# A change to a kernel

A Trainium2 kernel in raw Bass. Each change is traced through the code before it is run; then its result is given, and at the end why.

## The inputs

From the reference program:

~~~python
D_MODEL = 1024
BATCH = 1
SEQ = 1024
DEPTH = 1
DEC_BATCH = 8
DEC_SEQ = 4
PAST_LEN = 256
PAGE_SIZE = 128
HEAD_DIM = 64
W_FOX = D_MODEL // 4
W_NSA = D_MODEL // 4
W_HG = D_MODEL // 2
H_FOX = W_FOX // HEAD_DIM
H_NSA = W_NSA // HEAD_DIM
DK_HG = 128
DV_HG = 128
H_HG = W_HG // DV_HG
N_NSA_BRANCH_KV = 6
P_IN = 3 * W_FOX + H_FOX + W_NSA + N_NSA_BRANCH_KV * HEAD_DIM + 3 * H_NSA + 2 * H_HG * DK_HG + 2 * W_HG
Q_BLOCK = 128
FOX_FGATE_BIAS = 4.0
CMP_LEN = 32
CMP_STRIDE = 16
CMP_HIDDEN = 128
SLC_LEN = 64
SLC_TOPN = 16
N_LOCAL_FORCED = 2
WINDOW = 512
N_BUCKETS = 32
MAX_DIST = 128
HG_CHUNK = 64
N_EXPERTS = 16
N_GROUPS = 4
E_PER_GROUP = N_EXPERTS // N_GROUPS
TOPK = 2
D_EXPERT = 256
ALPHA = (2 * DEPTH) ** 0.25
BETA = (8 * DEPTH) ** -0.25
EPS = 1e-5
NEG = -1e30
BIG = 1e30
TINY = 1e-30
F32 = jnp.float32
kernel_name = 'hybrid_fox_nsa_hgrn2_grouped_moe_step'
~~~

The reference program's inputs, by name, type and shape:

~~~text
x_prompt: float32 [1, 1024, 1024]
x_sample: float32 [8, 4, 1024]
cache_fox_kv: float32 [1, 20, 128, 2, 4, 64]
cache_fox_logf: float32 [1, 20, 128, 4]
cache_nsa_kv: float32 [1, 20, 128, 4, 64]
state_nsa_win: float32 [1, 8, 256, 2, 64]
state_hgrn: float32 [1, 8, 4, 128, 128]
page_table: int32 [8, 2]
ln_in_g: float32 [1024]
ln_in_b: float32 [1024]
w_in: float32 [1, 1024, 3472]
b_in: float32 [1, 3472]
hg_lb_logits: float32 [1, 512]
hg_norm_g: float32 [1, 128]
nsa_cmp_w1: float32 [1, 2, 32, 64, 128]
nsa_cmp_w2: float32 [1, 2, 128, 64]
nsa_cmp_pe: float32 [1, 2, 32, 64]
rel_bias_table: float32 [32, 4]
w_out: float32 [1, 1024, 1024]
ln1_g: float32 [1, 1024]
ln1_b: float32 [1, 1024]
router_w: float32 [1024, 16]
router_bias: float32 [16]
exp_w1: float32 [1, 16, 1024, 256]
exp_w3: float32 [1, 16, 1024, 256]
exp_w2: float32 [1, 16, 256, 1024]
ln2_g: float32 [1, 1024]
ln2_b: float32 [1, 1024]
~~~

## The kernel

This version passes the check below. Parts that the changes do not touch are left out, as marked.

~~~python
import math
from contextlib import ExitStack
import numpy as np
import concourse.bass as bass
from concourse import mybir
F32 = mybir.dt.float32
I32 = mybir.dt.int32
ALU = mybir.AluOpType
ACT = mybir.ActivationFunctionType
AXX = mybir.AxisListType.X
P = 128
D = 1024
NC = D // P
SEQ = 1024
DB, DS = 8, 4
NS = DB * DS
NTOK = SEQ + NS
NT = 9
PAST, PAGE = 256, 128
NP = PAST // PAGE
H, HD = 4, 64
# ... lines 22 to 28 left out
NLIM = -(-NTOK // HR)
assert HALVES == 4 * SEG
ALPHA = 2 ** 0.25
EPS = 1e-5
MASKED = -1e30
# ... lines 34 to 40 stand in the diff
P_IN = 3472
SLCW, WINW = 1151, 767
STRIPW = SLCW + WINW
HALF_GELU = NCMP + DB * NCMPS
GELU = 2 * HALF_GELU
WINDOWS = NTOK // 16 + 16 * DB - 1
ROUTED = (range(0, 4), range(4, 6), range(6, 9))
SK = PAST + NS
SKC = SK + NCMPS
def rows(t):
    return P if t < 8 else NS
# ... lines 52 to 54 left out
def shape_constants():
    parts, at = [], 0
    def put(name, a):
        nonlocal at
        full = np.zeros((P, a.shape[1]), np.float32)
# ... lines 60 to 64 left out
    put("ident", np.eye(P))
# ... lines 66 to 71 left out
    q_of, bk = i // 32, i % 32
# ... lines 73 to 115 left out
CW = sum(w for _, w in CONST.values())
# ... lines 117 to 119 left out
        self.sems, self.count, self.at = {}, {}, {}
# ... lines 121 to 125 left out
    def add(self, key, n, events):
        s = self.sem(key)
        self.count[key] += n
        for x in events:
            self.at[x] = (key, self.count[key])
        return s, n
class Engine:
    def __init__(self, ev, e, name):
        self.ev, self.e, self.name, self.jobs = ev, e, name, {}
    def stage(self, name):
        self.key = f"{name}_by_{self.name}"
    def at(self, event):
        key, n = self.ev.known[event] if self.ev.known else ("counting", 1)
        return self.ev.sem(key), n
    def own(self):
        return self.ev.sem(self.last), self.ev.count[self.last]
    def done(self, *events):
        self.last = self.key
        return self.ev.add(self.key, 1, events)
    def moved(self, key, event=None):
# ... lines 146 to 152 stand in the diff
        n = self.jobs[ring] = self.jobs.get(ring, -1) + 1
        return self.banks[ring][n % len(self.banks[ring])]
    def filled(self, ring, *events):
        return self.done(("filled", ring, self.jobs[ring]), *events)
    def full(self, ring):
        return self.at(("filled", ring, self.jobs.get(ring, -1) + 1))
    def job(self, ring):
        return self.bank(ring)
    def drained(self, ring, *events):
        return self.done(("drained", ring, self.jobs[ring]), *events)
# ... lines 163 to 166 left out
def program(nc, ctx, I, O_, known):
    ev = Events(nc, ctx, known)
    arena = ctx.enter_context(nc.sbuf_tensor("arena", [P, 53200], F32))
    banks = {r: [ctx.enter_context(nc.psum_tensor(f"{r}{n}", [P, 512], F32))[:, :] for n in range(4)] for r in ("vec", "act")}
    banks["turned"], banks["summed"] = banks["act"][0:3], banks["act"][3:4]
    x_spill = nc.dram_tensor("x_spill", (P, NT * D), F32, kind="Internal").ap()
# ... lines 173 to 177 left out
        def take(self, n, *shape, dt=F32):
            a = arena[:, self.at:self.at + n]
            self.at += n
            assert self.at <= 53200, self.at
            if dt is not F32:
                a = a.bitcast(dt)
            if len(shape) == 1:
                a = a.rearrange("p (a b) -> p a b", a=shape[0])
            if len(shape) == 2:
                a = a.rearrange("p (a b c) -> p a b c", a=shape[0], b=shape[1])
            return a
# ... lines 189 to 191 left out
    consts = z.take(CW)
    C = {n: consts[:, a:a + w] for n, (a, w) in CONST.items()}
    ident, ones = C["ident"], C["ones"]
    ln_g, ln_b = z.take(D), z.take(D)
    eps_col = z.take(1)
    stats, mv, rstd = z.take(NT * 12, NT), z.take(NT * 2, NT), z.take(NT)
# ... lines 198 to 201 left out
    pt_sb, tabX = z.take(16, dt=I32), z.take(H)
# ... lines 203 to 209 left out
    tail = 53200 - 2 * 4096 - NC * NTOK
    z = Zone(tail)
    xT = z.take(NC * NTOK, NC)
    W = [z.take(4096, NC) for _ in range(2)]
    W_nkvg = Zone(z.at - 8192).take(NC * 400, NC)
    X1 = Zone(tail - NT * D).take(NT * D, NT)
# ... lines 216 to 220 left out
    shared = z.at
    b_v, lvmask, reset, bcol, ebl = z.take(512), z.take(1024, 8, dt=I32), z.take(NTOK), z.take(20), z.take(16)
    hk, hb, ke = (z.take(NTOK) for _ in range(3))
    zs = Zone(z.at)
# ... lines 225 to 230 stand in the diff
    V, AT, ATs, Sall, KeT = z.take(NT * P, NT), z.take(SEQ, 8), z.take(NS), z.take(9 * P, 9), z.take(9 * P, 9)
    S0, VM = z.take(DB * P, DB), z.take(DB * P, DB)
    assert z.at <= tail, (z.at, tail)
    z = Zone(shared)
# ... lines 235 to 253 left out
    Wo = [Zone(attention_end + n * 4096).take(4096, NC) for n in (1, 0)]
    QN0 = Zone(attention_end).take(4 * SEQ, 4)
    assert attention_end + 4096 <= top
    zr = Zone(attention_end + NC * D)
    KC, VC, KCs, VCs, LFc = zr.take(64), zr.take(64), zr.take(120), zr.take(DB * 64, DB), zr.take(DB * NP * H, DB, NP)
    z = Zone(body + 4 * NTOK)
    X = z.take(NT * D, NT)
    zs = Zone(z.at)
    FoxK, FoxV, VV = zs.take(DB * NP * 256, DB, NP), zs.take(DB * NP * 256, DB, NP), zs.take(DB * PAST, DB, NP)
# ... lines 263 to 301 left out
    w_blocks = [[(0, HQ + h * P, P), (P, HF + h * P, P), (2 * P, HG + h * P, P), (3 * P, HI + h * P, P)] for h in range(H)]
    w_blocks.append([x for h in range(H) for x in ((h * P, FQ + h * HD, HD), (h * P + HD, NQ + h * HD, HD))])
    w_blocks.append([(0, FK, 512)])
    w_blocks.append([(0, NKV, 396), (396, FF, 4)])
    def pieces_of(k):
        return [(k, m, third) for m in ((1, 0, 2) if k < H else range(H)) for third in THIRDS]
# ... lines 308 to 310 left out
    w_view = I["w_in"][0].rearrange("(c p) n -> p c n", p=P)
    PAIRS = [(h, i, kinds) for h in range(H) for i in range(8) for kinds in (("fox", "slc"), ("win", "cmp"))]
    def unit_keys(kind, i):
        if kind == "cmp":
            return 0, min(8 * i + 7, NCMP), 1
        first = max(0, i - 4) if kind == "win" else 0
# ... lines 317 to 325 left out
    def bias_pieces(h, i, kind, a, n):
        first, L, _ = unit_keys(kind, i)
# ... lines 328 to 337 left out
    def least(i, kind, j):
        return 3 + 4 * j + sum(len(bias_pieces(0, i, kind, a, n)) for k, a, n in score_chunks(i, (kind,)))
# ... lines 340 to 348 left out
    x1_rows = nc.dram_tensor("x1_rows", (NTOK, D), F32, kind="Internal").ap()
    y_rows = nc.dram_tensor("y_rows", (SLOTS, D), F32, kind="Internal").ap()
    block = ctx.enter_context(nc.Block())
    def bcast(src, n):
        return bass.AP(src.tensor, src.offset, [[0, P], [1, n]])
# ... lines 354 to 357 left out
    def load_gate_up(e, stream, expert, **only):
        slot, one = (stream + 1) % 4, bass.ds(expert, 1)
        for dst, src in ((Wgu[:, slot, :, 0:FE], I["exp_w1"]), (Wgu[:, slot, :, FE:], I["exp_w3"])):
            e.dma_start(dst, src[0, one].rearrange("e (c p) f -> p (e c) f", p=P), **only).then_inc(msem[f"gu{stream}_loaded"], 16)
    def load_down(e, stream, expert, **only):
        slot, one = (stream + 1) % 4, bass.ds(expert, 1)
        e.dma_start(Wd[:, slot], I["exp_w2"][0, one].rearrange("e (c p) f -> p (e c) f", p=P), **only).then_inc(msem[f"d{stream}_loaded"], 16)
    @block.sync
    def _(e):
        E = Engine(ev, e, "sync")
        xp, xs = I["x_prompt"][0], I["x_sample"].rearrange("b t d -> (b t) d")
# ... lines 369 to 396 stand in the diff
        e.dma_start(b_nkvg[:, 0:396], bcast(b[NKV:NKV + 396], 396)).then_inc(*E.moved("attn_in"))
        e.dma_start(b_nkvg[:, 396:400], bcast(b[FF:FF + 4], 4)).then_inc(*E.moved("attn_in"))
# ... lines 399 to 405 stand in the diff
            e.dma_start(strip_rows[h], bcast(strip_row[h], STRIPW)).then_inc(*E.moved("strips_spread", "strips spread"))
        for h in range(H):
            if h:
                e.wait_ge(*E.at(("hgrn done", h - 1)))
            e.dma_start(S0, I["state_hgrn"][0, :, h].rearrange("b d v -> d b v")).then_inc(*E.moved("s0_in", ("s0", h)))
            load_w(2 + h)
        load_w(6)
        e.dma_start(w2[:, :, 0:64], I["nsa_cmp_w2"][0].rearrange("k x d -> x k d")).then_inc(*E.moved("cmp_in"))
        e.dma_start(pe_sb[0:32, :].rearrange("l (k d) -> l k d", k=2), I["nsa_cmp_pe"][0].rearrange("k l d -> l k d")).then_inc(*E.moved("pe_in"))
# ... lines 415 to 417 left out
        def load_strips(h):
            at = strip_rows.offset + h * P * STRIPW
            e.dma_start(strip_s[h % 2], bass.AP(strip_rows.tensor, at + 127, [[STRIPW - 1, P], [1, 1024]])).then_inc(*E.moved(f"strip{h % 2}_in", ("strips", h)))
        def load_local_strips(h):
            at = strip_rows.offset + h * P * STRIPW
            e.dma_start(strip_w[h % 2], bass.AP(strip_rows.tensor, at + SLCW + 127, [[STRIPW - 1, P], [1, 640]])).then_inc(*E.moved(f"strip{h % 2}_in", ("strips", h)))
        load_strips(0)
        load_strips(1)
        e.wait_ge(*E.at("table_in"))
        kvp = I["cache_fox_kv"][0].rearrange("n p k h d -> n p k (h d)")
        nkp = I["cache_nsa_kv"][0]
        lfp = I["cache_fox_logf"][0]
        def page_of(n):
            return bass.ds(e.value_load(pt_sb[0:1, n:n + 1], min_val=0, max_val=kvp.shape[0] - 1), 1)
        for n in range(DB * NP):
            e.dma_start(KVT[:, n // NP, n % NP, :], nkp[page_of(n), :, 0:2].rearrange("a p k d -> p (a k d)")).then_inc(*E.moved("cmp_cache_in"))
        e.wait_ge(*E.at(("w_in used", 5)))
        for kv in range(2):
            for odd in range(2):
                src = I["nsa_cmp_w1"][0, kv].rearrange("(j two) d x -> two d j x", two=2)
                e.dma_start(w1c[64 * odd:64 * odd + 64, kv], src[odd]).then_inc(*E.moved(f"cmp{kv}_in"))
        e.wait_ge(*E.at(("w_in used", 6)))
        load_local_strips(0)
        load_local_strips(1)
        e.wait_ge(*E.at("VC ready"))
        for n in range(DB * NP):
            e.dma_start(LFc[:, n // NP, n % NP, :], lfp[page_of(n)].rearrange("a p x -> p (a x)")).then_inc(*E.moved("decay_cache_in"))
        for b in range(DB):
            for j in range(NP):
                e.dma_start(KK[:, b, j, 64:128], nkp[page_of(b * NP + j), :, 2].rearrange("a p d -> p (a d)")).then_inc(*E.moved("sparse_keys_in"))
            e.dma_start(KK[:, b, :, 0:64], I["state_nsa_win"][0, b, :, 0].rearrange("(j p) d -> p j d", p=P)).then_inc(*E.moved("sparse_keys_in"))
        wo = I["w_out"][0]
        wo_rows = [wo[0:256].rearrange("(h p) n -> p h n", p=HD), wo[256:512].rearrange("(h p) n -> p h n", p=HD), wo[512:1024].rearrange("(c p) n -> p c n", p=P)]
        def load_wo(half, chunks):
            cols, name = slice(half * 512, half * 512 + 512), f"wo{half}_in"
            if chunks.start < 4:
                e.dma_start(Wo[half][0:64, chunks, :], wo_rows[0][:, chunks, cols]).then_inc(*E.moved(name))
                e.dma_start(Wo[half][64:128, chunks, :], wo_rows[1][:, chunks, cols]).then_inc(*E.moved(name))
            else:
                e.dma_start(Wo[half][:, chunks, :], wo_rows[2][:, chunks.start - 4:chunks.stop - 4, cols]).then_inc(*E.moved(name))
        load_wo(0, slice(0, 4))
        load_wo(0, slice(4, 8))
        e.dma_start(rw[:, :, 0:NE], I["router_w"].rearrange("(c p) n -> p c n", p=P)).then_inc(*E.moved("router_in"))
        e.dma_start(rbias, bcast(I["router_bias"], NE)).then_inc(*E.moved("router_in"))
        e.dma_start(ln_g, bcast(I["ln1_g"][0], D)).then_inc(*E.moved("ln1_in"))
        e.dma_start(ln_b, bcast(I["ln1_b"][0], D)).then_inc(*E.moved("ln1_in"))
# ... lines 464 to 474 left out
        def load_residual(t):
            e.dma_start(X[:rows(t), t, :], x_spill[:rows(t), t * D:(t + 1) * D]).then_inc(*E.moved(f"xres{t}_in"))
# ... lines 477 to 481 left out
        for b in range(DB):
            for j in range(NP):
                e.dma_start(VV[:, b, j, 64:128], nkp[page_of(b * NP + j), :, 3].rearrange("a p d -> p (a d)")).then_inc(*E.moved("sparse_values_in"))
            e.dma_start(VV[:, b, :, 0:64], I["state_nsa_win"][0, b, :, 1].rearrange("(j p) d -> p j d", p=P)).then_inc(*E.moved("sparse_values_in"))
# ... lines 486 to 491 left out
        e.dma_start(ln_g, bcast(I["ln2_g"][0], D)).then_inc(*E.moved("ln2_in"))
        e.dma_start(ln_b, bcast(I["ln2_b"][0], D)).then_inc(*E.moved("ln2_in"))
# ... lines 494 to 503 left out
        def next_gate_up(j, p):
            first, second = ((stream, expert_at(stream, j), fresh_at(stream, j)) for stream in (p, 2 + p))
            e.wait_ge(msem["gu_filled"], 2 * j + p - 1)
            for stream, expert, fresh in (first, second):
                load_gate_up(e, stream, expert, cond=fresh)
        def next_down(j, p):
            first, second = ((stream, expert_at(stream, j), fresh_at(stream, j)) for stream in (p, 2 + p))
            e.wait_ge(msem["dn_filled"], 4 * j + 2 * p - 2)
            for stream, expert, fresh in (first, second):
# ... lines 513 to 523 left out
        for t in range(NT):
            e.wait_ge(*E.at(("y normalised", t)))
            e.dma_start(yp[t * P:(t + 1) * P] if t < 8 else ys, X[:rows(t), t, :]).then_inc(*E.moved("y_out"))
        e.wait_ge(*E.at("y_out"))
    @block.tensor
    def _(e):
        E = Engine(ev, e, "tensor")
# ... lines 531 to 556 stand in the diff
                last = mm(bk[:, 0:n], W[k % 2][:, c, m * P:(m + 1) * P], xT[:, c, a:a + n], start=c == 0, stop=c == NC - 1)
            last.then_inc(*E.filled("act", ("w_in used", k)))
        def project_values(h):
            for tiles in (range(0, 4), range(4, 8), range(8, 9)):
                e.wait_ge(*E.free("vec"))
                bk = E.bank("vec")
                for t in tiles:
                    r, o = rows(t), t % 4 * P
                    for c in range(NC):
                        last = mm(bk[:r, o:o + P], xT[:, c, t * P:t * P + r], W[h % 2][:, c, 3 * P:4 * P], start=c == 0, stop=c == NC - 1)
                last.then_inc(*E.filled("vec", ("w_in used", h)))
        def sample_tile(w, width, k):
# ... lines 569 to 571 left out
            for c in range(NC):
                for g in range(4):
                    last = mm(bk[NS * g:NS * g + NS, 0:n], xT[:, c, SEQ:], w[:, c, g * n:(g + 1) * n], start=c == 0, stop=c == NC - 1)
            last.then_inc(*E.filled("vec", ("w_in used", k)))
        def token_tile(t, w, width, k):
            if t == 8:
                return sample_tile(w, width, k)
            r = rows(t)
            e.wait_ge(*E.free("vec"))
            bk = E.bank("vec")
# ... lines 582 to 591 stand in the diff
            in_levels, in_outputs, in_sums = pieces_during(h)
            project_values(h)
            for l in range(8):
                for x in [("level q", h, l), ("level k", h, l)] if l < 7 else [("k", h), ("projected", h, 0)]:
# ... lines 596 to 611 left out
            for g in range(2):
                e.wait_ge(*E.free("act"))
                bk = E.bank("act")
                for c in range(4):
                    last = e.transpose(bk[:, c * P:(c + 1) * P], ke[:, (4 * g + c) * P:(4 * g + c + 1) * P], ident)
# ... lines 617 to 619 left out
            e.transpose(bk[:NS, 0:P], ke[:, SEQ:], ident).then_inc(*E.filled("act"))
            e.wait_ge(*E.at(("KeT", h)))
            e.wait_ge(*E.at(("V ready", h)))
# ... lines 623 to 681 left out
        e.wait_ge(*E.at(("w_in", 5)))
# ... lines 683 to 736 left out
        def scores(d):
            h, i, kinds = PAIRS[d]
            for j, a, n in score_chunks(i, kinds):
                kind = kinds[j]
                first, L, nb = unit_keys(kind, i)
# ... lines 742 to 764 left out
        def values(d):
# ... lines 766 to 776 left out
            else:
                bk = E.banks["summed"][0]
                first, L, nb = unit_keys("win", i)
# ... lines 780 to 950 left out
        def turn_x1(t):
            e.wait_ge(*E.at(("x1", t)))
            r = rows(t)
            for half in range(2):
                ring = "act" if half else "vec"
# ... lines 956 to 960 left out
        def route_logits(g):
            tiles = ROUTED[g]
# ... lines 963 to 1019 left out
        bk = E.bank("vec")
# ... lines 1021 to 1025 left out
        bk = E.bank("vec")
        for x in range(2 * NT):
            e.wait_ge(*E.at(("rows placed", x // NT)))
# ... lines 1029 to 1040 left out
        def turn_hidden(k, b):
# ... lines 1042 to 1044 left out
            e.transpose(ht_bank[:, P:2 * P], hid[b][:, P:2 * P], ident).then_inc(msem["ht_filled"], 1)
# ... lines 1046 to 1089 left out
        E.stage("combine")
        e.wait_ge(*E.at("weights spread"))
        e.wait_ge(msem["y_right"], TILES + 1)
        for t in range(NT):
            r = rows(t)
            e.wait_ge(*E.at(("gathered", t)))
            for half in range(2):
                o = slice(half * 512, half * 512 + 512)
# ... lines 1098 to 1100 left out
                    last = mm(bk[:r], weigh[:r, n, t, 0:r], gathered[:r, 2 * (t % 4) + n, o], start=n == 0, stop=n == 1)
                last.then_inc(*E.filled("vec", ("combined", t)))
    @block.scalar
    def _(e):
# ... lines 1105 to 1119 stand in the diff
                e.wait_ge(*E.full("act"))
# ... lines 1121 to 1134 stand in the diff
            e.wait_ge(*E.full("act"))
            bk = E.job("act")
            if k < H:
                dst = (HQs, HZ, HY)[m][k % 2]
                act(dst[:, a:a + n], bk[:, 0:n], ACT.Identity, bias=bcol[:, 4 * m + k:4 * m + k + 1]).then_inc(*E.drained("act", ("projected", k, m)))
                return
            w = min(n, SEQ - a)
            last = act(QT[:, m, a:a + w], bk[:, 0:w], ACT.Identity, bias=bcolq[:, 1, m:m + 1], scale=-HD ** -0.5)
            if w < n:
                last.then_inc(*E.done())
                last = act(QTs[:, m, :], bk[:, w:n], ACT.Identity, bias=bcolq[:, 0, m:m + 1], scale=HD ** -0.5)
            last.then_inc(*E.drained("act", "QT ready"))
        def softplus(h):
            e.wait_ge(*E.own())
            act(ke, HZ[h % 2], ACT.Abs).then_inc(*E.done())
            e.wait_ge(*E.own())
            act(ke, ke, ACT.Exp, scale=-1.0).then_inc(*E.done())
            e.wait_ge(*E.own())
# ... lines 1153 to 1158 stand in the diff
        for h in range(H):
            in_levels, in_outputs, in_sums = pieces_during(h)
            hz, hy = HZ[h % 2], HY[h % 2]
            oraw = hz
            if h:
                e.wait_ge(*E.at(("hgrn done", h - 1)))
            if h == H - 1:
                e.wait_ge(*E.at("bcolq ready"))
            e.wait_ge(*E.at(("projected", h, 2)))
            act(hs, hy, ACT.Exp, scale=-1.0).then_inc(*E.done(("gate exp", h)))
            e.wait_ge(*E.at(("g-z", h)))
            act(hk, hk, ACT.Exp).then_inc(*E.done(("k", h)))
            e.wait_ge(*E.at(("b", h)))
            act(qe, hb, ACT.Exp).then_inc(*E.done(("exp b", h)))
            e.wait_ge(*E.at(("bl-b", h)))
            act(ke, ke, ACT.Exp).then_inc(*E.done(("decay to end", h)))
            for l in range(7):
                n = NTOK if l >= 5 else SEQ
                e.wait_ge(*E.at(("diff", h, l)))
                act(lev[l % 2][:, 0:n], lev[l % 2][:, 0:n], ACT.Exp).then_inc(*E.done(("decay", h, l)))
                if l >= 2:
                    projected(*in_levels[l - 2])
            for piece in in_levels[5:]:
                projected(*piece)
# ... lines 1183 to 1199 left out
            e.wait_ge(*E.at(("eps", 0)))
            for a, n in THIRDS:
                e.wait_ge(*E.full("act"))
                bk = E.job("act")
                act(lev[1][:, a:a + n], bk[:, 0:n], ACT.Ln, scale=1.0 / P, bias=eps_col[:, 0:1]).then_inc(*E.drained("act"))
            e.wait_ge(*E.own())
            act(lev[1], lev[1], ACT.Exp, scale=-0.5).then_inc(*E.done(("rrms", h)))
# ... lines 1207 to 1209 left out
        for t in range(8):
            e.wait_ge(*E.full("act"))
            bk = E.job("act")
            e.copy(KT[0:64, :, t * P:(t + 1) * P], bk[0:64].rearrange("p (c n) -> p c n", c=4)).then_inc(*E.drained("act", "KT by act"))
        for b in range(0, DB, 2):
# ... lines 1215 to 1217 left out
            for kv in range(2):
                turned = bk[64 * kv:64 * kv + 64].rearrange("p (w r two) -> p two r w", r=8, two=2)
                for odd in range(2):
                    last = e.copy(tokens2[64 * odd:64 * odd + 64, kv, :, at:at + PAST // 8], turned[:, odd])
                    last.then_inc(*(E.drained("act", "pairs by act") if kv and odd else E.done()))
        e.wait_ge(*E.at("gate logits"))
        act(LF, tmp9[:, :, 0:4], ACT.Abs).then_inc(*E.done())
        act(GT, tmp9[:, :, 4:16], ACT.Exp, scale=-1.0).then_inc(*E.done("gate exps"))
        e.wait_ge(*E.own())
        act(LF, LF, ACT.Exp, scale=-1.0).then_inc(*E.done())
        e.wait_ge(*E.own())
        act(LF, LF, ACT.Ln, bias=1.0).then_inc(*E.done("fox softplus"))
        e.wait_ge(*E.at(("w_in used", 6)))
        e.wait_ge(*E.at("QT ready"))
# ... lines 1232 to 1234 left out
        def gelu_exp(kv):
            u = gu[:, kv * HALF_GELU:(kv + 1) * HALF_GELU]
            e.wait_ge(*E.at(("gelu inner", kv)))
            act(u, u, ACT.Exp, scale=-1.5957691216057308).then_inc(*E.done(("gelu exp", kv)))
        def compressed_keys():
# ... lines 1240 to 1242 left out
            e.copy(KCs[64:128, :], bk[64:128, NCMP:HALF_GELU]).then_inc(*E.drained("act", "KC ready"))
# ... lines 1244 to 1251 left out
        for it in range(n + 3):
# ... lines 1253 to 1269 left out
                        e.copy(turned_tiles(d)[j][:w, a:a + k, :], bk[:w, 0:k * P].rearrange("p (c n) -> p c n", c=k)).then_inc(*E.drained("turned", ("pt", d, j)))
            if it >= 4 and it % 2 == 0:
                sums(it - 3)
            if it < n:
                h, i, kinds = PAIRS[it]
                for j, kind in enumerate(kinds):
                    _, L, _ = unit_keys(kind, i)
# ... lines 1277 to 1286 left out
        def sparse_keys_turned():
            for b in range(0, DB, 2):
                e.wait_ge(*E.full("act"))
                bk = E.job("act")
                e.copy(KK[:, b:b + 2].rearrange("p b j n -> p (b j n)"), bk).then_inc(*E.drained("act", "sparse keys turned"))
        def fox_keys_turned():
            for b in range(DB):
                e.wait_ge(*E.full("act"))
                bk = E.job("act")
                e.copy(FoxK[:, b].rearrange("p j n -> p (j n)"), bk).then_inc(*E.drained("act", "fox keys turned"))
        def sample_exps():
            for k in range(4):
                e.wait_ge(*E.at(("sample scores", k)))
                x = Ss[k][:, 0:(SK if k < 3 else NCMPS)]
                act(x, x, ACT.Exp, bias=sm[:, k:k + 1], accum_out=ss[:, k:k + 1]).then_inc(*E.done(("sample exp", k)))
# ... lines 1302 to 1355 left out
        def gate_exp(k, b):
# ... lines 1357 to 1359 left out
            act(eb[b], gu_bank[b][:, 0:FE], ACT.Exp, scale=-1.0).then_inc(msem["exp_done"], 1)
# ... lines 1361 to 1379 left out
        for t in range(NT):
            rstd_of("ln2", t)
    @block.vector
    def _(e):
# ... lines 1384 to 1418 stand in the diff
                e.wait_ge(*E.full("vec"))
                bk = E.job("vec")
# ... lines 1421 to 1433 stand in the diff
        e.memset(skew(reset, SEQ, [DS, DB]), 0.0).then_inc(*E.done())
        e.wait_ge(*E.at("attn_in"))
# ... lines 1436 to 1441 stand in the diff
            hz, hq, hy = HZ[h % 2], HQs[h % 2], HY[h % 2]
            oraw = hz
            e.wait_ge(*E.own())
            e.wait_ge(*E.at(("softplus", h)))
            e.wait_ge(*E.at(("projected", h, 1)))
            stt(lev[0], hz, 0.0, ke, ALU.min, ALU.subtract).then_inc(*E.done())
            e.wait_ge(*E.own())
            tt(hk, lev[0], hz, ALU.subtract).then_inc(*E.done(("g-z", h)))
# ... lines 1450 to 1454 left out
            for n, c, a in ((P, 8, 0), (DS, DB, SEQ)):
# ... lines 1456 to 1458 left out
                tt(v[0], ends, v[1], ALU.subtract).then_inc(*E.done(("bl-b", h)))
            e.wait_ge(*E.at(("exp b", h)))
            cp(ebl[:, 0:8], skew(qe, P - 1, [P, 8])).then_inc(*E.done())
            cp(ebl[:, 8:16], skew(qe, SEQ + DS - 1, [DS, DB])).then_inc(*E.done(("ebl", h)))
# ... lines 1463 to 1468 left out
            for l in range(10):
                if l < 7:
# ... lines 1471 to 1473 left out
                    tt(lv[:, :, 0, :], refs(l), b[:, :, 0, :], ALU.subtract).then_inc(*E.done())
                    tt(lv[:, :, 1, :], b[:, :, 1, :], refs(l), ALU.subtract).then_inc(*E.done(("diff", h, l)))
# ... lines 1476 to 1479 left out
                if l == 1:
# ... lines 1481 to 1487 left out
                    tt(V[:NS, 8, :], bk[:NS, 0:P], b_v[:NS, h * P:(h + 1) * P], ALU.add).then_inc(*E.drained("vec", ("V ready", h)))
# ... lines 1489 to 1513 left out
            for g in range(2):
                e.wait_ge(*E.full("vec"))
                bk = E.job("vec")
                if g == 0:
                    e.wait_ge(*E.at(("filled", "vec", E.jobs["vec"] + 1)))
# ... lines 1519 to 1523 left out
            ts(hs, hs, 1.0, None, ALU.add).then_inc(*E.done())
            e.wait_ge(*E.own())
            e.reciprocal(hs, hs).then_inc(*E.done())
# ... lines 1527 to 1530 left out
            stt(oraw, oraw, bcol[:, 12:13], lev[1], ALU.mult, ALU.mult).then_inc(*E.done())
# ... lines 1532 to 1548 left out
        def pairs_of(bk, n, at):
            for kv in range(2):
                turned = bk[64 * kv:64 * kv + 64, 0:n].rearrange("p (w r two) -> p two r w", r=8, two=2)
# ... lines 1552 to 1583 left out
        for src, dst in ((nkvg, tmp9[:, 0:8, :]), (nkvg8[:NS].rearrange("p (a n) -> p a n", a=1), tmp9[:NS, 8:9, :])):
# ... lines 1585 to 1692 left out
        for it in range(n + 3):
# ... lines 1694 to 1746 left out
        def sample_scores():
            e.wait_ge(*E.own())
            for k in range(4):
                w = SK if k < 3 else NCMPS
                bias = f_bias if k == 0 else s_bias[:, 0:SK] if k < 3 else s_bias[:, SK:SKC]
# ... lines 1752 to 1894 left out
        bk = E.job("vec")
# ... lines 1896 to 1916 left out
        for dst, whole, op, by in ((tile_of, tile_int, ALU.logical_shift_right, 6), (row_of, row_int, ALU.bitwise_and, HR - 1)):
# ... lines 1918 to 1930 left out
        bk = E.job("vec")
# ... lines 1932 to 1946 left out
        def silu(k, b):
            g, u = gu_bank[b][:, 0:FE], gu_bank[b][:, FE:]
            e.wait_ge(msem["exp_done"], k + 1)
            ts(eb[b], eb[b], 1.0, None, ALU.add).then_inc(msem["silu_steps"], 1)
            e.wait_ge(msem["silu_steps"], 3 * k + 1)
            e.reciprocal(eb[b], eb[b]).then_inc(msem["silu_steps"], 1)
# ... lines 1953 to 1956 left out
        def output(k, b, buffer):
# ... lines 1958 to 1960 left out
            for half, done in enumerate(("y_left", "y_right")):
                e.wait_ge(msem["dn_filled"], 2 * k + 1 + half)
                stt(ysb[b][:, half, :], rows_[:, half * 512:half * 512 + 512], ALPHA, dn_bank[half], ALU.mult, ALU.add).then_inc(msem[done], 1)
# ... lines 1964 to 1979 left out
        E.stage("combine")
        def last_step(t):
            x, r = X[:rows(t), t, :], rows(t)
            e.wait_ge(*E.at(("rstd", "ln2", t)))
            stt(x, x, rstd[:r, t:t + 1], ln_b[:r], ALU.mult, ALU.add).then_inc(*E.done(("y normalised", t)))
        e.wait_ge(*E.at("ln2_in"))
        for t in range(NT):
            r, sums = rows(t), []
            for half in range(2):
                e.wait_ge(*E.full("vec"))
                sums.append(E.job("vec"))
                e.bn_stats(stats[:r, t, 6 * half:6 * half + 6], sums[half][:r]).then_inc(*E.done())
            e.wait_ge(*E.own())
            e.bn_aggr(mv[:r, t, :], stats[:r, t, :]).then_inc(*E.done())
            e.wait_ge(*E.own())
            ts(rstd[:r, t:t + 1], mv[:r, t, 1:2], EPS / ALPHA ** 2, None, ALU.add).then_inc(*E.done(("variance", "ln2", t)))
            E.jobs["vec"] -= 1
            for half in range(2):
                o = slice(half * 512, half * 512 + 512)
                stt(X[:r, t, o], sums[half][:r], mv[:r, t, 0:1], ln_g[:r, o], ALU.subtract, ALU.mult).then_inc(*E.drained("vec"))
                E.jobs["vec"] += 1 - half
            e.wait_ge(*E.own())
            if t:
                last_step(t - 1)
        last_step(NT - 1)
    @block.gpsimd
# ... lines 2006 to 2013 stand in the diff
            e.wait_ge(*E.at(("ebl", h)))
            e.wait_ge(*E.at(("projected", h, 0)))
            tt(qe, qe, HQs[h % 2], ALU.mult).then_inc(*E.done(("qe", h)))
            e.wait_ge(*E.at(("decay to end", h)))
# ... lines 2018 to 2028 left out
        E.stage("p2b")
        for b in range(DB):
            e.dma_start(O_["new_nsa_win_s"][0, b, 0:PAST - DS].rearrange("t k d -> t (k d)"), I["state_nsa_win"][0, b, DS:].rearrange("t k d -> t (k d)")).then_inc(*E.moved("kv_out"))
        e.wait_ge(*E.at("fkv ready"))
        e.wait_ge(*E.at("nkvg ready"))
        e.wait_ge(*E.at("LF ready"))
# ... lines 2035 to 2041 left out
        for b in range(DB):
            e.dma_start(O_["new_nsa_win_s"][0, b, PAST - DS:].rearrange("t k d -> t (k d)"), nkvg8[DS * b:DS * b + DS, 256:384]).then_inc(*E.moved("kv_out"))
        E.stage("attn")
# ... lines 2045 to 2059 left out
        for t in range(NT):
            e.wait_ge(*E.at(("x1", t)))
            e.dma_start(x1_rows[t * P:t * P + rows(t)], X[:rows(t), t, :]).then_inc(*E.moved("x1_stored", "x1 stored"))
# ... lines 2063 to 2075 left out
        for k in range(TILES):
# ... lines 2077 to 2083 left out
            if 3 <= k < 3 + NT:
                for n in range(2):
                    e.tensor_scalar(weigh[:, n, k - 3, :], ident, c12[:, n, k - 3:k - 2], None, ALU.mult).then_inc(*E.done("weights spread"))
# ... lines 2087 to 2089 left out
        for t in range(NT):
            if t >= 4:
                e.wait_ge(*E.at(("combined", t - 4)))
            for n in range(2):
                e.indirect_dma_start(gathered[:rows(t), 2 * (t % 4) + n, :], None, y_rows,
                                     bass.IndirectOffsetOnAxis(ap=s_int[:rows(t), n, t:t + 1], axis=0)).then_inc(*E.moved(f"gather{t % 4}", ("gathered", t)))
# ... lines 2096 to 2114 left out
~~~

## The check

Each version is built for the chip and then run in the instruction-level simulator with its race detector on. The run must end, and the outputs must be finite and agree with the reference within bounds. A version can fail by a data race, a semaphore race, a deadlock, NaN or inf, wrong values, a read of memory that it has not written, or a refusal by the build. The simulator fills memory that was never written with NaN and refuses most reads of bytes that still belong to an earlier tile.

## Change 1, to the kernel above

~~~diff
--- before.py
+++ after.py
@@ -34,7 +34,7 @@
 FLOOR = -1e29
 TINY = 1e-30
 LEVELS = (64, 32, 16, 8, 4, 2, 1)
-GROUPS = (range(0, 3), range(3, 7), range(7, 9))
+GROUPS = (range(0, 3), range(3, 6), range(6, 9))
 CHUNKS = ((0, 512), (512, 512), (1024, 32))
 THIRDS = ((0, 352), (352, 352), (704, 352))
 FQ, FK, FV, FF, NQ, NKV, NG, HQ, HF, HI, HG = 0, 256, 512, 768, 772, 1028, 1412, 1424, 1936, 2448, 2960
@@ -146,7 +146,7 @@
         return self.ev.add(key, 16, [event or key])
     def free(self, ring):
         n, depth = self.jobs.get(ring, -1) + 1, len(self.banks[ring])
-        return self.at(("drained", ring, n - depth) if n >= depth else "consts_in")
+        return self.at(("drained", ring, n - depth) if n >= depth else "ident_in")
     def emptied(self, ring):
         return self.at(("drained", ring, self.jobs[ring]))
     def bank(self, ring):
@@ -225,6 +225,7 @@
     hs, qe = (z.take(NTOK) for _ in range(2))
     HQs, HZ, HY = ([Q4[:, n, :], z.take(NTOK)] for n in range(3))
     tab33, onehot, strip_tmp = zs.take(H), zs.take(STRIPW), zs.take(STRIPW)
+    lncol = zs.take(2 * NC, 2)
     assert max(z.at, zs.at) <= tail - NT * D
     z = Zone(tail - NT * D)
     lev = [z.take(NTOK) for _ in range(2)]
@@ -369,28 +370,28 @@
         for t in range(NT):
             e.dma_start(X1[:rows(t), t, :], xp[t * P:(t + 1) * P] if t < 8 else xs).then_inc(*E.moved(f"x{t}_in"))
             if t == 2:
-                e.dma_start(ln_g, bcast(I["ln_in_g"], D)).then_inc(*E.moved("ln_in"))
-                e.dma_start(ln_b, bcast(I["ln_in_b"], D)).then_inc(*E.moved("ln_in"))
-                e.dma_start(consts, I["consts"]).then_inc(*E.moved("consts_in"))
-                e.dma_start(pt_sb[0:1, :], I["page_table"].rearrange("b j -> (b j)").rearrange("(a n) -> a n", a=1)).then_inc(*E.moved("table_in"))
-                for q in range(DS):
-                    e.dma_start(tabX[32 * q:32 * q + 32, :], I["rel_bias_table"]).then_inc(*E.moved("tabx_in"))
-                e.dma_start(tab33[0:32, :], I["rel_bias_table"]).then_inc(*E.moved("tab_in"))
-                e.dma_start(tab33[32:33, :], I["masked_row"]).then_inc(*E.moved("tab_in"))
-                e.dma_start(onehot[0:33, :], I["bucket_rows"]).then_inc(*E.moved("tab_in"))
+                e.dma_start(ident, I["consts"][:, 0:P]).then_inc(*E.moved("ident_in"))
+                for n, name in enumerate(("ln_in_g", "ln_in_b")):
+                    e.dma_start(lncol[:, n, :], I[name].rearrange("(c p) -> p c", p=P), allow_slow_non_contiguous=True).then_inc(*E.moved("lncol_in"))
+        b = I["b_in"][0]
+        e.dma_start(bcol[:, 0:8], b[HQ:HQ + 1024].rearrange("(h p) -> p h", p=P), allow_slow_non_contiguous=True).then_inc(*E.moved("bcol_in"))
+        e.dma_start(bcol[:, 8:12], b[HG:HG + 512].rearrange("(h p) -> p h", p=P), allow_slow_non_contiguous=True).then_inc(*E.moved("bcol_in"))
+        e.dma_start(bcol[:, 12:13], I["hg_norm_g"][0].rearrange("(p a) -> p a", a=1), allow_slow_non_contiguous=True).then_inc(*E.moved("bcol_in"))
         def load_w(k):
             if k >= 2:
                 e.wait_ge(*E.at(("w_in used", k - 2)))
             dst = W_nkvg if k == 6 else W[k % 2]
-            for a, c, n in w_blocks[k]:
-                e.dma_start(dst[:, :, a:a + n], w_view[:, :, c:c + n]).then_inc(*E.moved(f"w{k % 2}_in", ("w_in", k)))
+            for a, c, n in ([w_blocks[0][x] for x in (1, 0, 2, 3)] if k == 0 else w_blocks[k]):
+                e.dma_start(dst[:, :, a:a + n], w_view[:, :, c:c + n]).then_inc(*E.ev.add(f"w{k % 2}_in", 16, [("w_in", k), ("w_in", k, a // P)]))
         load_w(0)
-        b = I["b_in"][0]
+        e.dma_start(consts[:, P:], I["consts"][:, P:]).then_inc(*E.moved("consts_in"))
+        e.dma_start(ln_g, bcast(I["ln_in_g"], D)).then_inc(*E.moved("ln_in"))
+        e.dma_start(ln_b, bcast(I["ln_in_b"], D)).then_inc(*E.moved("ln_in"))
+        e.dma_start(pt_sb[0:1, :], I["page_table"].rearrange("b j -> (b j)").rearrange("(a n) -> a n", a=1)).then_inc(*E.moved("table_in"))
+        for q in range(DS):
+            e.dma_start(tabX[32 * q:32 * q + 32, :], I["rel_bias_table"]).then_inc(*E.moved("tabx_in"))
         e.dma_start(b_v, bcast(b[HI:HI + 512], 512)).then_inc(*E.moved("hgrn_in"))
         e.dma_start(lvmask, I["level_masks"].rearrange("p (a b) -> p a b", a=8)).then_inc(*E.moved("hgrn_in"))
-        e.dma_start(bcol[:, 0:8], b[HQ:HQ + 1024].rearrange("(h p) -> p h", p=P), allow_slow_non_contiguous=True).then_inc(*E.moved("hgrn_in"))
-        e.dma_start(bcol[:, 8:12], b[HG:HG + 512].rearrange("(h p) -> p h", p=P), allow_slow_non_contiguous=True).then_inc(*E.moved("hgrn_in"))
-        e.dma_start(bcol[:, 12:13], I["hg_norm_g"][0].rearrange("(p a) -> p a", a=1), allow_slow_non_contiguous=True).then_inc(*E.moved("hgrn_in"))
         e.dma_start(bcolq[0:64, 0, :], b[FQ:FQ + 256].rearrange("(h p) -> p h", p=HD), allow_slow_non_contiguous=True).then_inc(*E.moved("attn_in"))
         e.dma_start(bcolq[64:128, 0, :], b[NQ:NQ + 256].rearrange("(h p) -> p h", p=HD), allow_slow_non_contiguous=True).then_inc(*E.moved("attn_in"))
         e.dma_start(b_fkv, bcast(b[FK:FK + 512], 512)).then_inc(*E.moved("attn_in"))
@@ -399,7 +400,6 @@
         e.wait_ge(*E.at("strip rows"))
         e.dma_start(strip_row, strip_tmp[0:H, :]).then_inc(*E.moved("strips_out", "strips stored"))
         load_w(1)
-        e.wait_ge(*E.at("x transposed pe"))
         e.wait_ge(*E.at("x_spill"))
         e.wait_ge(*E.at("strips stored"))
         for h in range(H):
@@ -531,26 +531,26 @@
         E.banks = banks
         mm = e.matmul
         E.stage("p1")
-        e.wait_ge(*E.at("consts_in"))
         e.wait_ge(*E.at("tab_in"))
         for a in range(0, STRIPW, 512):
             n = min(512, STRIPW - a)
-            e.wait_ge(*E.free("act"))
             bk = E.bank("act")
             mm(bk[0:H, 0:n], tab33[:33, :], onehot[:33, a:a + n], start=True, stop=True).then_inc(*E.filled("act"))
-        for t in range(NT):
-            e.wait_ge(*E.at(("x normal", t)))
-            r = rows(t)
-            for half in range(2):
-                ring = "act" if half else "vec"
+        e.wait_ge(*E.at("ident_in"))
+        def turn_normal(g):
+            for t in GROUPS[g]:
+                e.wait_ge(*E.at(("x normal", t)))
+            for c in range(NC):
+                ring = "act" if c % 2 else "vec"
                 e.wait_ge(*E.free(ring))
                 bk = E.bank(ring)
-                for c in range(4):
-                    last = e.transpose(bk[:, c * P:c * P + r], X1[:r, t, (4 * half + c) * P:(4 * half + c + 1) * P], ident[:r, :r])
-                last.then_inc(*E.filled(ring, "x transposed pe"))
+                for n, t in enumerate(GROUPS[g]):
+                    r = rows(t)
+                    last = e.transpose(bk[:, n * P:n * P + r], X1[:r, t, c * P:(c + 1) * P], ident[:r, :r])
+                last.then_inc(*E.filled(ring, ("x transposed pe", g)))
         def project(k, m, third):
             a, n = third
-            e.wait_ge(*E.at(("w_in", k)))
+            e.wait_ge(*E.at(("w_in", k, m) if k == 0 else ("w_in", k)))
             e.wait_ge(*E.free("act"))
             bk = E.bank("act")
             for c in range(NC):
@@ -582,10 +582,18 @@
             for c in range(NC):
                 last = mm(bk[:r, 0:width], xT[:, c, t * P:t * P + r], w[:, c, 0:width], start=c == 0, stop=c == NC - 1)
             last.then_inc(*E.filled("vec", ("w_in used", k)))
-        e.wait_ge(*E.at("xT by vec"))
-        e.wait_ge(*E.at("xT by act"))
-        for piece in pieces_of(0):
+        for g in range(2):
+            turn_normal(g)
+        for n, piece in enumerate(pieces_of(0)):
+            if n < 3:
+                e.wait_ge(*E.at(("xT ready", n)))
+            if n == 2:
+                e.wait_ge(*E.at("xT by vec"))
             project(*piece)
+            if n == 0:
+                turn_normal(2)
+        e.wait_ge(*E.at(("w_in", 0)))
+        e.wait_ge(*E.at("consts_in"))
         for h in range(H):
             E.stage("hgrn")
             hq = HQs[h % 2]
@@ -1105,15 +1113,18 @@
         E = Engine(ev, e, "scalar")
         E.banks = banks
         act = e.activation
-        def rsqrt_of_variance(tag, between=lambda g: None):
-            E.stage(tag)
-            for g, tiles in enumerate(GROUPS):
-                r = rstd[:, tiles[0]:tiles[-1] + 1]
-                e.wait_ge(*E.at(("variances", tag, g)))
-                act(r, r, ACT.Ln).then_inc(*E.done())
-                e.wait_ge(*E.own())
-                act(r, r, ACT.Exp, scale=-0.5).then_inc(*E.done(("rstd", tag, g)))
-                between(g)
+        def roots(g):
+            r = rstd[:, GROUPS[g][0]:GROUPS[g][-1] + 1]
+            e.wait_ge(*E.at(("variances", "ln0", g)))
+            act(r, r, ACT.Sqrt).then_inc(*E.done(("rstd", "ln0", g)))
+        def turned(g, rings=("vec", "act")):
+            a, n = GROUPS[g][0] * P, sum(rows(t) for t in GROUPS[g])
+            for c in range(NC):
+                ring = "act" if c % 2 else "vec"
+                if ring in rings:
+                    e.wait_ge(*E.full(ring))
+                    bk = E.job(ring)
+                    act(xT[:, c, a:a + n], bk[:, 0:n], ACT.Identity, bias=lncol[:, 1, c:c + 1], scale=lncol[:, 0, c:c + 1]).then_inc(*E.drained(ring, ("xT ready", g)))
         def transposed(dst, tag, tiles=range(NT)):
             for t in tiles:
                 r = rows(t)
@@ -1121,14 +1132,21 @@
                 bk = E.job("act")
                 e.copy(dst[:, 4:8, t * P:t * P + r], bk.rearrange("p (c n) -> p c n", c=4)[:, :, 0:r]).then_inc(*E.drained("act", tag))
         E.stage("ln0")
+        e.wait_ge(*E.at(("eps", 0)))
+        act(rstd[:, 0:1], eps_col, ACT.Sqrt).then_inc(*E.done("root table"))
         for a in range(0, STRIPW, 512):
             n = min(512, STRIPW - a)
             e.wait_ge(*E.full("act"))
             bk = E.job("act")
             act(strip_tmp[0:H, a:a + n], bk[0:H, 0:n], ACT.Identity, scale=-1.0).then_inc(*E.drained("act", "strip rows"))
-        rsqrt_of_variance("ln0", lambda g: transposed(xT, "xT by act", GROUPS[g - 1] if g else ()))
-        transposed(xT, "xT by act", GROUPS[-1])
-        e.wait_ge(*E.at("hgrn_in"))
+            if a == 512:
+                roots(0)
+        e.wait_ge(*E.at("lncol_in"))
+        roots(1)
+        turned(0)
+        roots(2)
+        turned(1)
+        e.wait_ge(*E.at("bcol_in"))
         E.stage("hgrn")
         def projected(k, m, third):
             a, n = third
@@ -1153,6 +1171,8 @@
             act(ke, ke, ACT.Ln, bias=1.0).then_inc(*E.done(("softplus", h)))
         for n, piece in enumerate(pieces_of(0)):
             projected(*piece)
+            if n == 0:
+                turned(2, ("act",))
             if n == 2:
                 softplus(0)
         e.wait_ge(*E.at("strips stored"))
@@ -1384,35 +1404,6 @@
         E = Engine(ev, e, "vector")
         E.banks = banks
         tt, ts, stt, cp = e.tensor_tensor, e.tensor_scalar, e.scalar_tensor_tensor, e.tensor_copy
-        def layer_norm(Xt, tag, loaded, name, between=lambda g: None, eps=EPS):
-            e.memset(mv, 1.0).then_inc(*E.done())
-            def last_steps(g):
-                e.wait_ge(*E.own())
-                e.wait_ge(*E.at(("rstd", tag, g)))
-                for t in GROUPS[g]:
-                    r = rows(t)
-                    stt(Xt[:r, t, :], Xt[:r, t, :], rstd[:r, t:t + 1], ln_b[:r], ALU.mult, ALU.add).then_inc(*E.done((name, t)))
-            for g, tiles in enumerate(GROUPS):
-                for t in tiles:
-                    r = rows(t)
-                    loaded(t)
-                    for half in range(2):
-                        e.bn_stats(stats[:r, t, 6 * half:6 * half + 6], Xt[:r, t, 512 * half:512 * half + 512]).then_inc(*E.done())
-                    if g and t == tiles[0]:
-                        last_steps(g - 1)
-                e.wait_ge(*E.own())
-                for t in tiles:
-                    r = rows(t)
-                    e.bn_aggr(mv[:r, t, :], stats[:r, t, :]).then_inc(*E.done())
-                e.wait_ge(*E.own())
-                ts(rstd[:, tiles[0]:tiles[-1] + 1], mv[:, tiles[0]:tiles[-1] + 1, 1], eps, None, ALU.add).then_inc(*E.done(("variances", tag, g)))
-                if g == 0:
-                    e.wait_ge(*E.at(f"{tag}_in" if tag != "ln0" else "ln_in"))
-                for t in tiles:
-                    r = rows(t)
-                    stt(Xt[:r, t, :], Xt[:r, t, :], mv[:r, t, 0:1], ln_g[:r], ALU.subtract, ALU.mult).then_inc(*E.done())
-                between(g)
-            last_steps(len(GROUPS) - 1)
         def transposed(dst, tag, tiles=range(NT)):
             for t in tiles:
                 r = rows(t)
@@ -1421,13 +1412,50 @@
                 cp(dst[:, 0:4, t * P:t * P + r], bk.rearrange("p (c n) -> p c n", c=4)[:, :, 0:r]).then_inc(*E.drained("vec", tag))
         E.stage("ln0")
         e.memset(eps_col, EPS).then_inc(*E.done(("eps", 0)))
-        layer_norm(X1, "ln0", lambda t: e.wait_ge(*E.at(f"x{t}_in")), "x normal",
-                   lambda g: transposed(xT, "xT by vec", GROUPS[g - 1] if g else ()))
-        transposed(xT, "xT by vec", GROUPS[-1])
+        e.memset(mv, 1.0).then_inc(*E.done())
+        for g, tiles in enumerate(GROUPS):
+            for t in tiles:
+                r = rows(t)
+                e.wait_ge(*E.at(f"x{t}_in"))
+                for half in range(2):
+                    e.bn_stats(stats[:r, t, 6 * half:6 * half + 6], X1[:r, t, 512 * half:512 * half + 512]).then_inc(*E.done())
+            e.wait_ge(*E.own())
+            for t in tiles:
+                r = rows(t)
+                e.bn_aggr(mv[:r, t, :], stats[:r, t, :]).then_inc(*E.done())
+            e.wait_ge(*E.own())
+            if g == 0:
+                e.wait_ge(*E.at("root table"))
+            r = rstd[:, tiles[0]:tiles[-1] + 1]
+            ts(r, mv[:, tiles[0]:tiles[-1] + 1, 1], EPS, None, ALU.add).then_inc(*E.done(("variances", "ln0", g)))
+            e.wait_ge(*E.at(("rstd", "ln0", g)))
+            e.reciprocal(r, r).then_inc(*E.done())
+            e.wait_ge(*E.own())
+            for t in tiles:
+                x, r = X1[:rows(t), t, :], rows(t)
+                ts(x, x, mv[:r, t, 0:1], rstd[:r, t:t + 1], ALU.subtract, ALU.mult).then_inc(*E.done(("x normal", t)))
+        e.wait_ge(*E.at("ln_in"))
+        def gain_and_shift(g):
+            e.wait_ge(*E.at(("x transposed pe", g)))
+            for t in GROUPS[g]:
+                x, r = X1[:rows(t), t, :], rows(t)
+                tt(x, x, ln_g[:r], ALU.mult).then_inc(*E.done())
+                e.wait_ge(*E.own())
+                tt(x, x, ln_b[:r], ALU.add).then_inc(*E.done(("x scaled", t)))
+        gain_and_shift(0)
+        gain_and_shift(1)
+        a, n = GROUPS[2][0] * P, sum(rows(t) for t in GROUPS[2])
+        E.jobs["vec"] = 7
+        e.wait_ge(*E.at("lncol_in"))
+        for c in range(0, NC, 2):
+            e.wait_ge(*E.full("vec"))
+            bk = E.job("vec")
+            ts(xT[:, c, a:a + n], bk[:, 0:n], lncol[:, 0, c:c + 1], lncol[:, 1, c:c + 1], ALU.mult, ALU.add).then_inc(*E.drained("vec", "xT by vec"))
+        gain_and_shift(2)
         E.stage("p2")
-        e.wait_ge(*E.at("x_spill"))
         e.wait_ge(*E.at("hgrn_in"))
-        e.wait_ge(*E.at("x transposed pe"))
+        e.wait_ge(*E.at("bcol_in"))
+        e.wait_ge(*E.at("consts_in"))
         e.memset(reset, 1.0).then_inc(*E.done())
         e.wait_ge(*E.own())
         e.memset(skew(reset, 0, [P, 8]), 0.0).then_inc(*E.done())
@@ -1436,6 +1464,7 @@
         ts(bcolq[:, 1, :], bcolq[:, 0, :], -HD ** -0.5, None, ALU.mult).then_inc(*E.done())
         e.wait_ge(*E.own())
         ts(bcolq[:, 0, :], bcolq[:, 0, :], HD ** -0.5, None, ALU.mult).then_inc(*E.done("bcolq ready"))
+        e.wait_ge(*E.at("x_spill"))
         e.wait_ge(*E.own())
         E.stage("hgrn")
         for h in range(H):
@@ -2006,8 +2035,11 @@
     def _(e):
         E = Engine(ev, e, "gpsimd")
         tt = e.tensor_tensor
+        e.dma_start(tab33[0:32, :], I["rel_bias_table"]).then_inc(*E.moved("tab_in"))
+        e.dma_start(tab33[32:33, :], I["masked_row"]).then_inc(*E.moved("tab_in"))
+        e.dma_start(onehot[0:33, :], I["bucket_rows"]).then_inc(*E.moved("tab_in"))
         for t in range(NT):
-            e.wait_ge(*E.at(("x normal", t)))
+            e.wait_ge(*E.at(("x scaled", t)))
             e.dma_start(x_spill[:rows(t), t * D:(t + 1) * D], X1[:rows(t), t, :]).then_inc(*E.moved("x_spill"))
         E.stage("hgrn")
         for h in range(H):
~~~

### Trace

1. Hunks in order.
- `GROUPS` becomes tiles 0-2, 3-5, 6-8.
- `free`: the first jobs of a ring wait on `ident_in` instead of `consts_in`.
- `lncol` is new, 16 words taken from `zs` after `strip_tmp`.
- Sync: `ident` is loaded alone; `lncol` and `bcol` get their own keys; `load_w` gives k=0 the block order 1,0,2,3 and adds events `("w_in", k, a // P)` on the one key `w{k % 2}_in`; the `tab_in` loads leave.
- Sync: the wait on "x transposed pe" is removed.
- Tensor: the strip matmuls lose `free("act")`; `turn_normal(g)` transposes per chunk c; `project` waits on `("w_in", 0, m)` for k=0.
- Tensor: `turn_normal` is interleaved with `pieces_of(0)`; waits on `("w_in", 0)` and `consts_in` follow.
- Scalar: `roots` (Sqrt), `turned` (gain and shift out of PSUM into `xT`), a warm-up Sqrt into `rstd[:, 0:1]`, `turned(2, ("act",))`.
- Vector: `layer_norm` is replaced by an inline version, `gain_and_shift`, `E.jobs["vec"] = 7`, four drains, and a later `x_spill` wait.
- GpSimd: issues the `tab_in` loads; the spill waits on "x scaled".

2. The weight semaphore. For k=0 the four DMAs are issued with no wait between them (`if k >= 2` is false), each with `E.ev.add("w0_in", 16, ...)`. `add` does `self.count[key] += n` and records each event at the new count. Order 1,0,2,3 has a = 128, 0, 256, 384, so `("w_in",0,1)` = 16, `("w_in",0,0)` = 32, `("w_in",0,2)` = 48, `("w_in",0,3)` = 64; `("w_in", 0)` is overwritten up to 64.

3. The waits on it. `pieces_of(0)` runs m = 1, 0, 2, three thirds each. Piece 0 executes `e.wait_ge(*E.at(("w_in", 0, 1)))`, that is `w0_in >= 16`. Can increments other than those of the first DMA meet 16? Each DMA spans 128 partitions and runs on up to 16 engines. The Trainium skill, page "DMA: Bandwidth & Descriptors", states that each engine posts its own +1, that completion is not first-in-first-out per issuing engine, and that with two DMAs in flight on one semaphore the later one's early completions can fill the count before the earlier one has landed. Eight engines finishing blocks 1 and 0 give 16 while eight others have not finished block 1. Nothing in `load_w` holds the second DMA until the first has completed. The waits at 16, 32 (m=0) and 48 (m=2) can each be met by different sets of increments; only 64 is unambiguous, and the code waits for 64 only after all nine pieces. The earlier line `e.wait_ge(*E.at(("w_in", k)))` waited for 64. This is a semaphore race, and the matmul reading `W[0][:, c, 128:256]` stands behind it.

4. Other DMA keys. `lncol_in` ends at 32, `bcol_in` at 48, `tab_in` at 48, `ln_in` at 32, `ident_in` at 16; `moved` records the key name at the last count, so each wait asks for the full total. `tab_in` is now issued from GpSimd alone. For k ≥ 1 `project` still waits on the full `("w_in", k)`.

5. The "act" ring. STRIPW = 1151 + 767 = 1918 gives four strip jobs 0-3 on banks 0-3, each a first use, so dropping `free` loses only a wait on constants that those matmuls do not read. Tensor then fills jobs 4-7 (g0), 8-11 (g1), 12 (piece 0), 13-16 (g2), 17 onward (pieces 1-8). Scalar drains strips 0-3, `turned(0)` 4-7, `turned(1)` 8-11, `projected` 12, `turned(2, ("act",))` 13-16, then 17. The two sequences agree.

6. The "vec" ring. Tensor fills 0-3, 4-7, 8-11. Scalar drains 0-7; vector sets its count to 7, so `full` asks for job 8 and it drains 8-11. `free("vec")` for job 4 waits on `("drained","vec",0)`, raised by scalar; for job 8 on drained 4, also scalar's. Widths are 384, 384 and 128+128+32 = 288 columns, inside one bank; `a` = 768 and n = 288 end at 1056 = NTOK. Vector and scalar work on different rings in group 2, hence different banks.

7. A cycle? Scalar: eps, warm-up, strips 0-1, `roots(0)`, strips 2-3, `roots(1)`, `turned(0)`, `roots(2)`, `turned(1)`. Vector: variances 0 needs only x loads and "root table", and each later variances g also follows `roots(g - 1)`; "x normal" g needs `roots(g)`. `turned(0)` needs tensor's g0, which needs "x normal" 0-2 and drained act 0-3, all earlier. `roots(2)` needs variances 2, which follows `roots(1)`. Tensor's g1 needs drains from `turned(0)`. Piece 0 needs "xT ready" 0 and drained act 8. `turn_normal(2)` needs act drains 9-12; scalar drains 12 in `projected` after tensor filled it. Vector's drains 8-11 follow `gain_and_shift(1)`, which needs `ln_in` and transposes already done. Sync reaches `ln_in` with no wait before it. The chain has no cycle.

8. Coverage of `xT` by thirds. Third 0 is columns 0-352, inside group 0 (0-384). Third 1 is 352-704, inside groups 0-1 (to 768). Third 2 is 704-1056 and waits on ("xT ready", 2) and "xT by vec". `project_values` comes after these waits on the same queue.

9. `rstd` and `X1`. The warm-up writes `rstd[:, 0:1]`; vector's first write there waits on "root table". Sqrt waits on variances, `reciprocal` on ("rstd","ln0",g), and `own()` precedes the use as a scalar. Rows 32-127 of tile 8 hold 1.0 from `memset(mv, 1.0)`, which an `own()` wait orders, so the root is finite. `gain_and_shift(g)` overwrites `X1` only after ("x transposed pe", g), recorded at the last chunk; matmuls complete in program order by the Trainium skill, page "PSUM — Partial Sum Buffer". Normalise, transpose, then per-partition gain and shift equals the old layer norm.

10. Aliasing. `lncol` lies in `zs`, which overlays `hs`, `qe`, the second buffer of `HQs` and part of that of `HZ` (1056 words each). Its offset is 4 + 2·1918 = 3840 to 3856, inside the fourth take, `HZ[1]` (3168-4224). `HZ[1]` is written by scalar in `projected(1, 1, ...)`, behind tensor's wait on "xT by vec", which covers vector's reads of `lncol`; scalar's own reads precede ("xT ready", 2). The removed "x transposed pe" waits are covered by `x_spill`, which follows "x scaled" 8 and so all transposes. Vector's moved `x_spill` wait still precedes the writes to `lev`; `reset` lies below `X1` by the assert. The lines that place `bcolq` are left out.

11. Weighing. No build refusal, deadlock or unwritten read follows from the printed lines. The one fault found is the wait `w0_in >= 16` in piece 0, repeated at 32 and 48, against four DMAs in flight on one semaphore; it is present in the program on every schedule, and the wait is met before the weight read that it fails to order. The forecast is a semaphore race, with a data race on `W[0]` as its consequence.

Verdict before the run: it fails with a semaphore race (chance of passing: 12 in 100).

### Result

The version failed with a semaphore race.

~~~text
SemaphoreRace: PE (I-2107) waits for semaphore $136 w0_in >= 16, which can be met by SP (I-67) (incremented it to 16) and also by SP (I-70) (incremented it to 64): on hardware the wait may pass after either.
~~~

## Trying a fix

Step 3 found this fault. PE (I-2107) is piece 0's wait, `w0_in >= 16`; SP (I-67) would be block 1's load and SP (I-70) block 3's, fourth in order, so 64 is the full count. Blocks 1, 0 and 2 each need a semaphore of their own.

~~~diff
--- before.py
+++ after.py
@@ -383,5 +383,6 @@
             dst = W_nkvg if k == 6 else W[k % 2]
             for a, c, n in ([w_blocks[0][x] for x in (1, 0, 2, 3)] if k == 0 else w_blocks[k]):
-                e.dma_start(dst[:, :, a:a + n], w_view[:, :, c:c + n]).then_inc(*E.ev.add(f"w{k % 2}_in", 16, [("w_in", k), ("w_in", k, a // P)]))
+                key = f"w{k % 2}_in" if k or a == 3 * P else f"w0_block{a // P}_in"
+                e.dma_start(dst[:, :, a:a + n], w_view[:, :, c:c + n]).then_inc(*E.ev.add(key, 16, [("w_in", k), ("w_in", k, a // P)]))
         load_w(0)
         e.dma_start(consts[:, P:], I["consts"][:, P:]).then_inc(*E.moved("consts_in"))
~~~

Each of the waits for blocks 1, 0 and 2 now asks for the only 16 its semaphore gets. Block 3, issued last, stays on `w0_in`, so `("w_in", 0)` means 16 there; the three other blocks were awaited earlier on the same queue. Block 2's wait precedes the release for `load_w(2)`, whose increments come after the wait at 16. The risks are three more semaphores, whose total is not printed, and a second fault behind the first. Chance of passing: 77 in 100.

The patched version passed the check.

The run confirms that the fault is closed in the simulator; the patched version was not run on a chip. The patch cures it: each per-block wait now asks for the full 16 of one DMA, and no wait is added. The price is three semaphores; block order and the early start stay. Waiting for the full 64 in `project` would also close it, but would give up the start per block. That I-67 is block 1's load stays an inference.

## Why change 1 failed

The deciding rule comes from the Trainium skill, page "DMA: Bandwidth & Descriptors". Engines post their increments independently, so when DMAs in flight share a semaphore, a later one's early completions can fill a partial count. In the passing kernel the same four loads shared `w0_in`, but `E.at(("w_in", k))` waited for the full 64.

By that page a chip is exposed too: the matmuls could read stale columns 128 to 255 of `W[0]` (not run).

The trace in hindsight. Step 3 decided it, with the counts of step 2.

The message reports only the wait at 16. The waits at 32 and 48 and the read of `W[0]` were not reported, and the patched version has none of these partial waits. Step 10 rested on left-out lines for `bcolq`, and placed the second buffers of `HQs`, `HZ`, `HY` by the printed `z.take` calls. The patched version alters only the semaphore that three of the first weight loads raise, so those doubts are closed for the simulator only.

To carry over. When a change splits one wait on a group of DMAs into earlier waits per DMA, check for each waited value that every increment it does not count is ordered after the wait, or after the increments that it counts. Where an increment is ordered after neither, a partial count on a shared semaphore does not say which DMA has landed.
